# A change to a kernel

A Trainium2 kernel in Tile for eight cores. Each change is traced through the code before it is run; then its result is given, and at the end why.

## The reference

~~~python
import math
import jax, jax.numpy as jnp
from jax import lax
import numpy as np
D_MODEL = 2048
BATCH = 1
SEQ = 512
DEPTH = 1
CHUNK = 64
LEFT_CHUNKS = 8
BAND = LEFT_CHUNKS + 1
N_HEADS = 16
HEAD_DIM = 64
ATTN_WIDTH = N_HEADS * HEAD_DIM
MAX_REL = 128
POOL_WINDOWS = (2, 4, 8, 16)
N_POOL_GROUPS = len(POOL_WINDOWS)
POOL_WIDTH = D_MODEL // 2
POOL_GROUP = POOL_WIDTH // N_POOL_GROUPS
IN_WIDTH = 3 * ATTN_WIDTH + POOL_WIDTH + 2 * D_MODEL
D_FF = ((8 * D_MODEL + 3 * 256 - 1) // (3 * 256)) * 256
EPS = 1e-6
NEG_INF = -1e30
kernel_name = "hybrid_chunk_attn_pool_gated_block"
def rms_norm(x, g):
    xf = x.astype(jnp.float32)
    y = xf * lax.rsqrt(jnp.mean(xf * xf, axis=-1, keepdims=True) + EPS)
    return (y * g.astype(jnp.float32)).astype(x.dtype)
def chunked_rel_attention(q, k, v, rel_bias):
    B, S, _ = q.shape
    nc = S // CHUNK
    qc = q.reshape(B, nc, CHUNK, N_HEADS, HEAD_DIM)
    pad = ((0, 0), (LEFT_CHUNKS * CHUNK, 0), (0, 0))
    kp = jnp.pad(k, pad).reshape(B, nc + LEFT_CHUNKS, CHUNK, N_HEADS, HEAD_DIM)
    vp = jnp.pad(v, pad).reshape(B, nc + LEFT_CHUNKS, CHUNK, N_HEADS, HEAD_DIM)
    band_idx = jnp.arange(nc)[:, None] + jnp.arange(BAND)[None, :]
    kb = kp[:, band_idx].reshape(B, nc, BAND * CHUNK, N_HEADS, HEAD_DIM)
    vb = vp[:, band_idx].reshape(B, nc, BAND * CHUNK, N_HEADS, HEAD_DIM)
    scale = 1.0 / math.sqrt(HEAD_DIM)
    s = jnp.einsum('bnihd,bnjhd->bhnij', qc, kb).astype(jnp.float32) * scale
    i = jnp.arange(CHUNK)
    j = jnp.arange(BAND * CHUNK)
    dist = LEFT_CHUNKS * CHUNK + i[:, None] - j[None, :]
    rel_idx = jnp.clip(dist, -MAX_REL, MAX_REL) + MAX_REL
    bias = rel_bias.astype(jnp.float32)[:, rel_idx]
    key_pos = (jnp.arange(nc)[:, None] - LEFT_CHUNKS) * CHUNK + j[None, :]
    valid = key_pos >= 0
    s = s + bias[None, :, None]
    s = jnp.where(valid[None, None, :, None, :], s, NEG_INF)
    p = jax.nn.softmax(s, axis=-1).astype(v.dtype)
    o = jnp.einsum('bhnij,bnjhd->bnihd', p, vb)
    return o.reshape(B, S, ATTN_WIDTH)
def multiscale_pool(u, pool_w, pool_scale):
    B, S, _ = u.shape
    uf = u.astype(jnp.float32)
    cs = jnp.concatenate([jnp.zeros((B, 1, POOL_WIDTH), jnp.float32),
                          jnp.cumsum(uf, axis=1)], axis=1)
    t = jnp.arange(S)
    outs = []
    for g, w in enumerate(POOL_WINDOWS):
        sl = slice(g * POOL_GROUP, (g + 1) * POOL_GROUP)
        lo = jnp.maximum(t + 1 - w, 0)
        cnt = (t + 1 - lo).astype(jnp.float32)[None, :, None]
        mean = (cs[:, 1:, sl] - cs[:, lo, sl]) / cnt
        outs.append(mean - uf[..., sl])
    d = jnp.stack(outs, axis=2).astype(u.dtype)
    y = jnp.einsum('bsgc,gce->bsge', d, pool_w).reshape(B, S, POOL_WIDTH)
    return y * pool_scale
def swiglu(h, w_gate_up, w_down):
    gu = h @ w_gate_up
    gate, up = gu[..., :D_FF], gu[..., D_FF:]
    return (jax.nn.silu(gate) * up) @ w_down
def setup_float32(seed: int = 0) -> dict:
    key = jax.random.key(0)
    ks = jax.random.split(key, 16)
    f32 = jnp.float32
    def nrm(k, shape, fan_in):
        return jax.random.normal(k, shape, f32) * (fan_in ** -0.5)
    def gain(k, shape):
        return 1.0 + 0.02 * jax.random.normal(k, shape, f32)
    return {
        "x": jax.random.normal(ks[0], (BATCH, SEQ, D_MODEL), f32),
        "norm_mix": gain(ks[1], (DEPTH, D_MODEL)),
        "w_in": nrm(ks[2], (DEPTH, D_MODEL, IN_WIDTH), D_MODEL),
        "rel_bias": 0.1 * jax.random.normal(ks[3], (DEPTH, N_HEADS, 2 * MAX_REL + 1), f32),
        "pool_w": nrm(ks[4], (DEPTH, N_POOL_GROUPS, POOL_GROUP, POOL_GROUP), POOL_GROUP),
        "pool_scale": gain(ks[5], (DEPTH, POOL_WIDTH)),
        "w_branch_a": nrm(ks[6], (DEPTH, ATTN_WIDTH, D_MODEL), ATTN_WIDTH),
        "w_branch_b": nrm(ks[7], (DEPTH, POOL_WIDTH, D_MODEL), POOL_WIDTH),
        "w_out": nrm(ks[8], (DEPTH, D_MODEL, D_MODEL), D_MODEL),
        "norm_ffn": gain(ks[9], (DEPTH, D_MODEL)),
        "w_gate_up": nrm(ks[10], (DEPTH, D_MODEL, 2 * D_FF), D_MODEL),
        "w_down": nrm(ks[11], (DEPTH, D_FF, D_MODEL), D_FF),
        "norm_final": gain(ks[12], (D_MODEL,)),
    }
def reference_float32(x, norm_mix, w_in, rel_bias, pool_w, pool_scale, w_branch_a, w_branch_b,
              w_out, norm_ffn, w_gate_up, w_down, norm_final):
    a0 = 3 * ATTN_WIDTH
    a1 = a0 + POOL_WIDTH
    a2 = a1 + D_MODEL
    for l in range(DEPTH):
        h = rms_norm(x, norm_mix[l])
        z = h @ w_in[l]
        q = z[..., :ATTN_WIDTH]
        k = z[..., ATTN_WIDTH:2 * ATTN_WIDTH]
        v = z[..., 2 * ATTN_WIDTH:a0]
        u = z[..., a0:a1]
        gate_a = jax.nn.sigmoid(z[..., a1:a2])
        gate_b = jax.nn.sigmoid(z[..., a2:])
        y_a = chunked_rel_attention(q, k, v, rel_bias[l])
        y_b = multiscale_pool(u, pool_w[l], pool_scale[l])
        merged = gate_a * (y_a @ w_branch_a[l]) + gate_b * (y_b @ w_branch_b[l])
        x = x + merged @ w_out[l]
        x = x + swiglu(rms_norm(x, norm_ffn[l]), w_gate_up[l], w_down[l])
    return rms_norm(x, norm_final)
_drawn_inputs = setup_float32
def setup_float32(seed=0):
    import zlib
    import numpy as np
    out = dict(_drawn_inputs(seed))
    spreads = {}
    factors = {'norm_mix': 5.199,
     'rel_bias': 8.0,
     'pool_scale': 5.705,
     'norm_ffn': 14.193,
     'norm_final': 8.448}
    for name, (base, spread) in spreads.items():
        noise = np.random.default_rng([zlib.crc32(name.encode()), seed]).standard_normal(out[name].shape)
        drawn = base * np.exp(spread * noise) if base else spread * noise
        out[name] = __import__('jax').numpy.asarray(drawn.astype(out[name].dtype))
    for name, factor in factors.items():
        out[name] = (out[name] * factor).astype(out[name].dtype)
    return out
def setup_inputs():
    return {k: jnp.asarray(v).astype(jnp.bfloat16) for k, v in setup_float32(0).items()}
def reference(**inputs):
    out = reference_float32(**{k: v.astype(jnp.float32) for k, v in inputs.items()})
    return jax.tree.map(lambda v: v.astype(jnp.bfloat16), out)
~~~

## The kernel

This version passes the check below. Lines that stand in the diff are not repeated here, as marked.

~~~python
import math
from contextlib import ExitStack
import ml_dtypes
import numpy as np
import concourse.bass as bass
import concourse.tile as tile
from concourse import mybir
BF = mybir.dt.bfloat16
F32 = mybir.dt.float32
ACT = mybir.ActivationFunctionType
ALU = mybir.AluOpType
AX = mybir.AxisListType
ALL = ("core_a", "core_b", "hbm")
GROUPS = [list(range(8))]
D = 2048
S = 512
FF = 5632
FFC = 704
EPS = 1e-6
def input_shard_spec():
    return {
        "w_branch_a": (None, None, ALL),
        "w_branch_b": (None, None, ALL),
        "w_out": (None, None, ALL),
# ... lines 25 to 32 stand in the diff
            n = min(t + 1, w)
            for s in range(max(0, t + 1 - w), t + 1):
                band[g, s, 0, t] += 1.0 / n
                band[g, s, 1, t] += 1.0 / w
            band[g, t, 0, t] -= 1.0
# ... lines 38 to 49 stand in the diff
    out = outs[0][0]
    pid = nc.partition_id(engines=[mybir.EngineType.SP])
    es = ExitStack()
    with es:
        cp = es.enter_context(tc.sbuf_pool(name="cp", bufs=1))
        wp = es.enter_context(tc.sbuf_pool(name="wp", bufs=1))
        rp = es.enter_context(tc.sbuf_pool(name="rp", bufs=1))
        sp = es.enter_context(tc.sbuf_pool(name="sp", bufs=2))
        ps = es.enter_context(tc.psum_pool(name="ps", bufs=1))
        def mm_ps(nm="mm"):
# ... lines 60 to 69 stand in the diff
        nc.gpsimd.affine_select(out=ident, in_=ident, compare_op=ALU.is_equal, fill=0.0, base=0, pattern=[[-1, 128]],
                                channel_multiplier=1)
        wa = wp.tile([128, 8, 256], BF, name="wa")
# ... lines 73 to 79 stand in the diff
        mpay = [rp.tile([128, 512], BF, name=f"mpay{h}") for h in range(2)]
        xpay = [rp.tile([128, 516], BF, name=f"xpay{h}") for h in range(2)]
        Rb = cp.tile([128, 512], F32, name="Rb")
        R2b = cp.tile([128, 512], F32, name="R2b")
        rcol = cp.tile([128, 4], F32, name="rcol")
        tg = cp.tile([128, 2, 4, 256], BF, name="tg")
        x1 = [cp.tile([128, 2, 256], BF, name=f"x1_{h}") for h in range(2)]
        aT = [cp.tile([128, 6, 256], BF, name=f"aT{h}") for h in range(2)]
        gv = cp.tile([16, 128], BF, name="gv")
        gv2 = cp.tile([10, 128], BF, name="gv2")
        gT = cp.tile([128, 26], F32, name="gT")
        gfin = cp.tile([128, 256], BF, name="gfin")
# ... lines 92 to 97 stand in the diff
        s1p = s1.enter_context(tc.sbuf_pool(name="s1p", bufs=1))
        xT = s1p.tile([128, 16, 512], BF, name="xT")
        win = s1p.tile([128, 16, 1024], BF, name="win")
        qk = s1p.tile([128, 2, 512], BF, name="qk")
        vu = s1p.tile([128, 4, 256], BF, name="vu")
# ... lines 103 to 109 stand in the diff
        xr = [s1p.tile([128, 2048], BF, name=f"xr{t}", tag="xr", bufs=2) for t in range(4)]
        wb = s1p.tile([128, 8, 256], BF, name="wb")
        dp = es.enter_context(tc.tile_pool(name="dp", bufs=1, space=bass.MemoryType.DRAM))
        rbd = dp.tile([2, 512], BF, name="rbd")
        ld = nc.sync.dma_start
        lda = nc.scalar.dma_start
        def wcols(k0, n, ks=slice(0, 16)):
            return w_in[128 * ks.start:128 * ks.stop, bass.ds(pid * n + k0, n)].rearrange("(k p) n -> p k n", p=128)
        def loads_a():
            lda(out=gv[:], in_=ins["norm_mix"][0].rearrange("(k p) -> k p", p=128))
            for c in (0, 1024):
                ld(out=xr[0][:, c:c + 1024], in_=x[0:128, c:c + 1024])
            ld(out=xr[1][:], in_=x[128:256, :])
            ld(out=rbx[:, 0:257], in_=rb[bass.ds(pid * 2, 2), :])
            for k in range(0, 16, 4):
                ld(out=win[:, k:k + 4, 512:768], in_=wcols(4096, 256, slice(k, k + 4)))
            for k in range(0, 16, 8):
                ld(out=win[:, k:k + 8, 768:1024], in_=wcols(6144, 256, slice(k, k + 8)))
        def loads_b():
            nc.vector.tensor_copy(rfar[:], rbx[:, 256:257])
            nc.vector.tensor_scalar(rbx[:, 0:257], rbx[:, 0:257], rfar[:], 8.0, op0=ALU.subtract, op1=ALU.mult)
# ... lines 131 to 146 stand in the diff
            ld(out=gv2[0:8, :], in_=ins["pool_scale"][0].rearrange("(k p) -> k p", p=128))
            ld(out=gv2[8:10, :], in_=ins["norm_ffn"][0, bass.ds(pid * 256, 256)].rearrange("(k p) -> k p", p=128))
            ld(out=wb[:], in_=ins["w_branch_b"][0].rearrange("(k p) n -> p k n", p=128))
            ld(out=wa[:], in_=ins["w_branch_a"][0].rearrange("(k p) n -> p k n", p=128))
        wguv = ins["w_gate_up"][0]
        def load_gu(pieces):
            for c0, f0, w, k0, k1 in pieces:
                nc.gpsimd.memset(wgu[0:1, k0:k0 + 1, c0:c0 + 1], 0.0)
            for c0, f0, w, k0, k1 in pieces:
                ld(out=wgu[:, k0:k1, c0:c0 + w],
                   in_=wguv[k0 * 128:k1 * 128, bass.ds(pid * FFC + f0, w)].rearrange("(k p) n -> p k n", p=128))
        GA = [(0, 0, 704, k, k + 4) for k in range(0, 16, 4)]
        UP = [(768, FF, 640, k, k + 4) for k in range(0, 16, 4)]
        UL = [(704, FF + 640, 64, 0, 16)]
        mm = nc.tensor.matmul
        def rstd(dst, ss):
            nc.vector.tensor_scalar(dst, ss, 1.0 / D, EPS, op0=ALU.mult, op1=ALU.add)
            nc.gpsimd.tensor_tensor(dst, dst, mhalf[:, 0:dst.shape[-1]], ALU.pow)
        def rows_rep(cols):
            rxs = []
            for c in cols:
                hi = sp.tile([128, 128], BF, name="rxh", bufs=4)
                lo = sp.tile([128, 128], BF, name="rxl", bufs=4)
                nc.vector.tensor_copy(hi[:], c.to_broadcast([128, 128]))
                nc.vector.tensor_tensor(lo[:], c.to_broadcast([128, 128]), hi[:], ALU.subtract)
                rxs.append((hi, lo))
            return rxs
        def rows_bcast(dst, rxs):
            p = mm_ps("rbc")
            for i, (hi, lo) in enumerate(rxs):
                for n, rx in enumerate((hi, lo)):
                    mm(p[:, 128 * i:128 * (i + 1)], lhsT=rx[:], rhs=ident, start=(n == 0), stop=(n == 1))
            nc.vector.tensor_copy(dst, p[:, 0:256])
        def bc3(ap2, n):
            return ap2.unsqueeze(1).to_broadcast([128, n, ap2.shape[-1]])
        def warmup():
            p = mm_ps("warm")
            for _ in range(7):
                mm(p[:], lhsT=warm[:, 0:128], rhs=warm[:], start=True, stop=True)
        def gains(c0, gv):
            n = gv.shape[0]
            p = tr_ps("gtr")
            nc.tensor.transpose(p[:, 0:n], gv[:], ident[0:n, 0:n])
            nc.vector.tensor_copy(gT[:, c0:c0 + n], p[:, 0:n])
        def xpose(t, b):
            p = ps.tile([128, 1024], BF, tag="mm", bufs=6, name="xtr")
            for j in range(8):
                k = 8 * b + j
                nc.tensor.transpose(p[:, 128 * j:128 * (j + 1)], xr[t][:, 128 * k:128 * (k + 1)], ident)
            return p
        def xpose_dve(p, t, b, j):
            k = 8 * b + j
            g = gmix[:, k:k + 4].unsqueeze(2).to_broadcast([128, 4, 128])
            nc.vector.tensor_tensor(xT[:, k:k + 4, 128 * t:128 * (t + 1)],
                                    p[:, 128 * j:128 * j + 512].rearrange("p (k t) -> p k t", k=4), g, ALU.mult)
        def xpose_act(p, t, b):
            for j in range(8):
                k = 8 * b + j
                nc.scalar.activation(xT[:, k, 128 * t:128 * (t + 1)], p[:, 128 * j:128 * j + 128], ACT.Copy,
                                     scale=gmix[:, k:k + 1])
        def xstat(t):
            ss = sp.tile([128, 1], F32, name="ss")
            if t == 3:
                s2 = sp.tile([128, 2], F32, name="ss3", bufs=1)
                for i in range(2):
                    xv = xr[t][:, 1024 * i:1024 * i + 1024]
                    nc.vector.scalar_tensor_tensor(aT[i][:, 0:4, :].rearrange("p j t -> p (j t)"), xv, 1.0, xv,
                                                   op0=ALU.mult, op1=ALU.mult, accum_out=s2[:, i:i + 1])
                nc.vector.tensor_tensor(ss[:], s2[:, 0:1], s2[:, 1:2], ALU.add)
            else:
                nc.scalar.activation(sqj, xr[t][:], ACT.Square, accum_out=ss[:])
            rstd(rcol[:, t:t + 1], ss[:])
        def rb_half(hf):
            rows_bcast(Rb[:, 256 * hf:256 * hf + 256], rows_rep([rcol[:, 2 * hf + i:2 * hf + i + 1] for i in range(2)]))
        def proj(p, hf, c0, m, ks=range(16)):
            tk = slice(256 * hf, 256 * hf + 256)
            for k in ks:
                mm(p[:, 256 * m:256 * m + 256], lhsT=win[:, k, c0 + 128 * m:c0 + 128 * m + 128], rhs=xT[:, k, tk],
# ... lines 225 to 236 stand in the diff
            for k in range(16):
                c0 = 512 + 256 * ab + 128 * m
                mm(p[:, 0:256], lhsT=win[:, k, c0:c0 + 128], rhs=xT[:, k, tk], start=(k == 0), stop=(k == 15))
            return p
        def gate_evac(p, hf, ab, m):
            z = sp.tile([128, 256], F32, name="zg0", tag="zf")
            nc.vector.tensor_tensor(z[:], p[:, 0:256], Rb[:, 256 * hf:256 * hf + 256], ALU.mult)
            nc.scalar.activation(tg[:, hf, 2 * ab + m, :], z[:], ACT.Tanh, scale=0.5)
        Ps, PTs = {}, {}
        def scores(t):
            P = Ps[t] = s1p.tile([128, 2, 512], BF, name="P", bufs=2)
            nk = 128 * (t + 1)
            sps = []
            for h in range(2):
                s = mm_ps("sp")
                sps.append(s)
                hp = slice(64 * h, 64 * h + 64)
                mm(s[:, 0:nk], lhsT=qk[hp, 0, 128 * t:128 * t + 128], rhs=qk[hp, 1, 0:nk], start=True, stop=False)
            for h in range(2):
                s = sps[h]
                if t >= 1:
                    mm(s[:, nk - 256:nk - 128], lhsT=han[:, h, 1, :], rhs=anti, start=False, stop=False)
                mm(s[:, nk - 128:nk], lhsT=han[:, h, 0, :], rhs=anti, start=False, stop=True)
                mx = sp.tile([128, 1], F32, name="mx")
                nc.vector.tensor_reduce(mx[:], s[:, 0:nk], AX.X, ALU.max)
                nb = sp.tile([128, 1], F32, name="nb")
                nc.vector.tensor_scalar(nb[:], mx[:], -0.125, None, op0=ALU.mult)
                sm = sp.tile([128, 1], F32, name="sm")
                nc.scalar.activation(P[:, h, 0:nk], s[:, 0:nk], ACT.Exp, bias=nb[:], scale=0.125, accum_out=sm[:])
                rs = sp.tile([128, 1], F32, name="rs")
                nc.vector.reciprocal(rs[:], sm[:])
                nc.vector.tensor_scalar(P[:, h, 0:nk], P[:, h, 0:nk], rs[:], None, op0=ALU.mult)
        def ptrans(t):
            P = Ps[t]
            nk = 128 * (t + 1)
            pt = tr_ps("ptr")
            for h in range(2):
                for j in range(t + 1):
                    nc.tensor.transpose(pt[:, 512 * h + 128 * j:512 * h + 128 * j + 128], P[:, h, 128 * j:128 * j + 128], ident)
            PT = PTs[t] = s1p.tile([128, 2, 512], BF, name="PT", bufs=2)
            nc.vector.tensor_copy(PT[:, :, 0:nk], pt[:].rearrange("p (h k) -> p h k", h=2)[:, :, 0:nk])
        def pv(yp, t):
            PT = PTs[t]
            c0 = 128 * (t % 2)
            for h in range(2):
                for j in range(t + 1):
                    mm(yp[64 * h:64 * h + 64, c0:c0 + 128], lhsT=vu[:, j, 64 * h:64 * h + 64],
                       rhs=PT[:, h, 128 * j:128 * j + 128], start=(j == 0), stop=(j == t))
            mm(yp[:, 256 + c0:256 + c0 + 128], lhsT=vu[:, t, 128:256], rhs=band[:, 0 if t == 0 else 1, :],
               start=True, stop=(t == 0))
            if t >= 1:
                mm(yp[:, 256 + c0:256 + c0 + 128], lhsT=vu[:, t - 1, 128:256], rhs=band[:, 2, :], start=False, stop=True)
        def y_evac(yp, hf):
            nc.scalar.activation(ypay[hf][:], yp[:], ACT.Copy)
# ... lines 291 to 299 stand in the diff
            for a in range(2):
                for e in range(2):
                    mm(p[:, 256 * a:256 * a + 256], lhsT=pwT[:, e, 256 * g + 128 * a:256 * g + 128 * a + 128],
                       rhs=wb[:, 2 * g + e, :], start=(e == 0), stop=(e == 1))
            nc.scalar.activation(wc[:, 2 * g:2 * g + 2, :], p[:].rearrange("p (a n) -> p a n", a=2), ACT.Copy)
        def merge(hf):
            for m in range(2):
                pa, pb = mm_ps("pa"), mm_ps("pb")
                for k in range(8):
                    mm(pa[:, 0:256], lhsT=wa[:, k, 128 * m:128 * m + 128], rhs=yall[hf][:, k, 0:256], start=(k == 0), stop=(k == 7))
                for k in range(8):
                    mm(pb[:, 0:256], lhsT=wc[:, k, 128 * m:128 * m + 128], rhs=yall[hf][:, k, 256:512], start=(k == 0), stop=(k == 7))
                t1 = sp.tile([128, 256], F32, name="t1", tag="zf")
                t2 = sp.tile([128, 256], F32, name="t2", tag="zf")
                nc.vector.scalar_tensor_tensor(t1[:], tg[:, hf, m, :], 1.0, pa[:, 0:256], op0=ALU.add, op1=ALU.mult)
                nc.vector.scalar_tensor_tensor(t2[:], tg[:, hf, 2 + m, :], 1.0, pb[:, 0:256], op0=ALU.add, op1=ALU.mult)
                nc.vector.tensor_tensor(mpay[hf][:, 256 * m:256 * m + 256], t1[:], t2[:], ALU.add)
        def wout(hf):
# ... lines 318 to 344 stand in the diff
        def ffn_bcast(hf, r2):
            rows_bcast(R2b[:, 256 * hf:256 * hf + 256], r2)
        def gu_mm(hf, p, c, c0):
            for k in range(16):
                mm(p[:, c:c + 256], lhsT=wgu[:, k, c0:c0 + 128], rhs=xall[hf][:, k // 2, 256 * (k % 2):256 * (k % 2) + 256],
                   start=(k == 0), stop=(k == 15))
        def gu_last_mm(hf):
            p = mm_ps("gup")
            gu_mm(hf, p, 0, 640)
            return p
        def gu_last_evac(hf, p):
            tk = slice(256 * hf, 256 * hf + 256)
            z = sp.tile([128, 256], F32, name="zf5", tag="zf")
            nc.vector.tensor_tensor(z[:], p[:, 0:256], R2b[:, tk], ALU.mult)
            s = sp.tile([128, 256], F32, name="sf5", tag="sf")
            nc.scalar.activation(s[64:128, :], z[0:64, :], ACT.Silu)
            nc.vector.tensor_tensor(aT[hf][64:128, 5, :], s[64:128, :], z[64:128, :], ALU.mult)
        def gu_part(hf, j, p, gu):
            gu_mm(hf, p, 256 * gu, gu * 768 + 128 * j)
        def gu_tile_mm(hf, j):
            p = mm_ps("gup")
            for gu in range(2):
                gu_part(hf, j, p, gu)
            return p
        def gu_tile_evac(hf, j, p):
            tk = slice(256 * hf, 256 * hf + 256)
            z = sp.tile([128, 2, 256], F32, name="zf")
            nc.vector.tensor_tensor(z[:], p[:].rearrange("p (m t) -> p m t", m=2), bc3(R2b[:, tk], 2), ALU.mult)
            s = sp.tile([128, 256], F32, name="sf")
            nc.scalar.activation(s[:], z[:, 0, :], ACT.Silu)
            nc.vector.tensor_tensor(aT[hf][:, j, :], s[:], z[:, 1, :], ALU.mult)
        def gu_tile(hf, j):
            gu_tile_evac(hf, j, gu_tile_mm(hf, j))
        MAN = {mybir.EngineType.PE, mybir.EngineType.Pool, mybir.EngineType.Activation, mybir.EngineType.SP}
        with tc.manual_schedule(engines=MAN | {mybir.EngineType.DVE}):
            nc.scalar.activation(mpay[0][:, 0:1], warm[:, 0:1], ACT.Copy)
            loads_a()
            warmup()
            gains(0, gv)
            px = {}
            for t in range(2):
                for b in range(2):
                    px[t, b] = xpose(t, b)
            for j in (0, 4):
                for t in range(2):
                    xpose_dve(px[t, 0], t, 0, j)
            for t in range(2):
                xpose_act(px[t, 1], t, 1)
            loads_b()
            xstat(0)
            xstat(1)
# ... lines 396 to 404 stand in the diff
            rb_half(0)
            for ab in range(2):
                for m in range(2):
                    gate_evac(gp[ab][m], 0, ab, m)
            for h in range(2):
                nc.vector.memset(han[0:64, h, 0, 0:64], -1e30)
            p = mm_ps("qkp")
# ... lines 412 to 434 stand in the diff
                y_evac(yp, 0)
# ... lines 436 to 442 stand in the diff
                gains(16, gv2)
                fold_scale()
                vu_mm(2)
# ... lines 446 to 461 stand in the diff
                yp = mm_ps("yp")
                pv(yp, 2)
# ... lines 464 to 488 stand in the diff
                for j in range(2):
                    gu_part(0, j, pg[j], 0)
                ffn_bcast(0, r2)
                gu_last_evac(0, pl)
                sq = wout(1)
                gu_part(0, 0, pg[0], 1)
                gu_tile_evac(0, 0, pg[0])
                x_stats(1, sq)
                bcast(5, xall[1][:], xpay[1][:], xall[1][:])
                nc.gpsimd.memset(wdn[0:1, 0:41:8, 0:1], 0.0)
                nc.gpsimd.memset(wdn[64:65, 40:41, 0:1], 0.0)
                wdv = ins["w_down"][0]
                wd5 = wdv.rearrange("(c r) n -> r c n", c=8)
                for j in range(5):
                    ld(out=wdn[:, 8 * j:8 * j + 8, :], in_=wd5[128 * j:128 * j + 128, :, :])
                for e in range(2):
                    ld(out=wdn[64 * e:64 * e + 64, 40:44, :], in_=wd5[640:704, e::2, :])
                gu_part(0, 1, pg[1], 1)
                gu_tile_evac(0, 1, pg[1])
        def down_mm(t, c0, w):
            hf, i = t // 2, t % 2
            p = mm_ps("dn")
            tk = slice(128 * i, 128 * i + 128)
            for j in range(6):
                for c in range(8 if j < 5 else 4):
                    if j < 5:
                        lt = actall[hf][:, c, 256 * j + 128 * i:256 * j + 128 * i + 128]
                    else:
                        lt = hx[hf][:, 2 * c, tk]
                    mm(p[:, 0:w], lhsT=lt, rhs=wdn[:, 8 * j + c, c0:c0 + w], start=(j == 0 and c == 0), stop=(j == 5 and c == 3))
                if j == 0:
# ... lines 520 to 536 stand in the diff
                return cc.remote_dma_broadcast_einops(actall[hf][:, :, 512 * i:min(512 * i + 512, 1280)],
                                                      aT[hf][:, 2 * i:min(2 * i + 2, 5), :].rearrange("p j t -> p (j t)"),
                                                      remote_sem=cc.sems[hf], repeat="R p f -> S p R f")
            def send_last(hf):
                inc = cc.remote_dma_broadcast_einops(hx[hf][0:64, :, :], aT[hf][64:128, 5, :], remote_sem=cc.sems[2 + hf],
                                                     repeat="R p f -> S p R f")
                cc.wait_inc(cc.sems[2 + hf], inc, acquire=[hx[hf][:]])
                ld(out=hx[hf][64:128, 0::2, :], in_=hx[hf][0:64, 1::2, :])
# ... lines 545 to 564 stand in the diff
                for j in (2, 3):
                    gu_tile(0, j)
                r2 = ffn_rows(1)
                inc += send_act(0, 1)
                gu_tile(0, 4)
                inc += send_act(0, 2)
                cc.wait_inc(cc.sems[0], inc, acquire=[actall[0][:]])
                pl = gu_last_mm(1)
                ffn_bcast(1, r2)
                gu_last_evac(1, pl)
                send_last(1)
                inc = 0
                for i in range(3):
                    for j in range(2 * i, min(2 * i + 2, 5)):
                        gu_tile(1, j)
                    inc += send_act(1, i)
                cc.wait_inc(cc.sems[1], inc, acquire=[actall[1][:]])
            with tc.manual_schedule(engines={mybir.EngineType.PE, mybir.EngineType.Pool, mybir.EngineType.DVE,
# ... lines 583 to 601 stand in the diff
~~~

## The check

Each version is built for the chip and then run in the instruction-level simulator with its race detector on. The run must end, and the outputs must be finite and agree with the reference within bounds. A version can fail by a data race, a semaphore race, a deadlock, NaN or inf, wrong values, a read of memory that it has not written, or a refusal by the build. The simulator fills memory that was never written with NaN and refuses most reads of bytes that still belong to an earlier tile. Tile gives a tile its slot at its first write; tiles of one tag take their slots in the order in which the code first writes them, while other ready work may be reordered; a deadlock over slots is found when the kernel is built.

## Change 1, to the kernel above

~~~diff
--- before.py
+++ after.py
@@ -25,8 +25,6 @@
         "w_down": (None, None, ALL),
     }
 def _consts():
-    ident = np.eye(128)
-    cb = np.concatenate([np.fliplr(ident), 2.0 * ident, np.ones((128, 2))], axis=1).astype(ml_dtypes.bfloat16)
     band = np.zeros((4, 128, 3, 128), np.float32)
     for g, w in enumerate((2, 4, 8, 16)):
         for t in range(128):
@@ -38,12 +36,10 @@
             band[g, t, 1, t] -= 1.0
             for s in range(t + 1 - w, 0):
                 band[g, 128 + s, 2, t] += 1.0 / w
-    return cb, band.reshape(4 * 128, 384).astype(ml_dtypes.bfloat16)
+    return band.reshape(4 * 128, 384).astype(ml_dtypes.bfloat16)
 def kernel(tc, ins, outs):
     nc = tc.nc
-    cb_np, band_np = _consts()
-    cb_d = nc.inline_tensor(cb_np, name="c_bf")
-    band_d = nc.inline_tensor(band_np, name="c_band")
+    band_d = nc.inline_tensor(_consts(), name="c_band")
     x = ins["x"][0]
     w_in = ins["w_in"][0]
     rb = ins["rel_bias"][0]
@@ -60,10 +56,10 @@
             return ps.tile([128, 512], F32, tag="mm", bufs=6, name=nm)
         def tr_ps(nm="tr"):
             return ps.tile([128, 1024], BF, tag="tr", bufs=2, name=nm)
-        cb = cp.tile([128, 258], BF, name="cb")
-        anti = cb[:, 0:128]
-        ident2 = cb[:, 128:256]
-        ones = cb[:, 256:257]
+        anti_t = cp.tile([128, 128], BF, name="anti")
+        anti = anti_t[:]
+        ones_t = cp.tile([128, 2], BF, name="ones")
+        ones = ones_t[:, 0:1]
         ident_t = cp.tile([128, 128], BF, name="ident")
         ident = ident_t[:]
         nc.gpsimd.memset(ident, 1.0)
@@ -73,7 +69,7 @@
         wc = wp.tile([128, 8, 256], BF, name="wc")
         wo = wp.tile([128, 16, 256], BF, name="wo")
         wgu = wp.tile([128, 16, 2 * FFC], BF, name="wgu")
-        mall = [rp.tile([128, 8, 516], BF, name=f"mall{h}") for h in range(2)]
+        mall = [rp.tile([128, 8, 520], BF, name=f"mall{h}") for h in range(2)]
         xall = [rp.tile([128, 8, 516], BF, name=f"xall{h}") for h in range(2)]
         yall = xall
         ypay = [rp.tile([128, 512], BF, name=f"ypay{h}") for h in range(2)]
@@ -92,6 +88,10 @@
         gmix, psc, gffn = gT[:, 0:16], gT[:, 16:24], gT[:, 24:26]
         mhalf = cp.tile([128, 2], F32, name="mhalf")
         nc.gpsimd.memset(mhalf[:], -0.5)
+        nc.gpsimd.memset(anti, 1.0)
+        nc.gpsimd.affine_select(out=anti, in_=anti, compare_op=ALU.is_equal, fill=0.0, base=-127, pattern=[[1, 128]],
+                                channel_multiplier=1)
+        nc.gpsimd.memset(ones_t[:], 1.0)
         warm = cp.tile([128, 512], BF, name="warm")
         nc.vector.memset(warm[:], 1.0)
         s1 = es.enter_context(ExitStack())
@@ -103,7 +103,7 @@
         han = s1p.tile([128, 2, 2, 128], BF, name="han")
         band = s1p.tile([128, 3, 128], BF, name="band")
         pwT = s1p.tile([128, 2, 1024], BF, name="pwT")
-        xo = cp.tile([128, 4, 256], BF, name="xo")
+        xo = cp.tile([128, 2, 512], BF, name="xo")
         rbx = ypay[1][0:2, :]
         rfar = s1p.tile([2, 1], F32, name="rfar")
         sqj = wc[:].rearrange("p k n -> p (k n)")
@@ -131,16 +131,17 @@
             nc.vector.memset(rbx[:, 257:512], 0.0)
             ld(out=rbd[:], in_=rbx)
             ld(out=win[:, :, 0:128], in_=wcols(0, 128))
-            ld(out=cb[:], in_=cb_d[:, :])
             src = rbd[0:1, 1:129]
             for h in range(2):
                 ld(out=han[:, h], in_=bass.AP(tensor=src.tensor, offset=src.offset + 512 * h, ap=[[1, 128], [128, 2], [1, 128]]))
             for k in range(0, 16, 8):
                 ld(out=win[:, k:k + 8, 128:256], in_=wcols(1024, 128, slice(k, k + 8)))
-            nc.sync.dma_start_transpose(out=xT[:, :, 256:512], in_=x[256:512, :])
+            for b in range(2):
+                nc.sync.dma_start_transpose(out=xT[:, 8 * b:8 * b + 8, 256:512], in_=x[256:512, 1024 * b:1024 * b + 1024])
             for n, c0 in enumerate((2048, 3072)):
                 ld(out=win[:, :, 256 + n * 128:384 + n * 128], in_=wcols(c0, 128))
             nc.sync.dma_start_transpose(out=pwT[:], in_=ins["pool_w"][0].rearrange("g c e -> (g c) e"))
+            nc.sync.dma_start_transpose(out=xo[:], in_=x[:, bass.ds(pid * 256, 256)])
             ld(out=band[:], in_=band_d[bass.ds((pid // 2) * 128, 128), :].rearrange("p (a t) -> p a t", a=3))
             ld(out=xr[2][:], in_=x[256:384, :])
             ld(out=xr[3][:], in_=x[384:512, :])
@@ -225,12 +226,18 @@
                    start=(k == 0), stop=(k == 15))
         def qk_evac(p, hf):
             tk = slice(256 * hf, 256 * hf + 256)
+            if hf == 1:
+                for m in range(2):
+                    nc.vector.tensor_tensor(qk[:, m, tk], p[m][:, 0:256], Rb[:, tk], ALU.mult)
+                return
             nc.vector.tensor_tensor(qk[:, :, tk], p[:].rearrange("p (m t) -> p m t", m=2), bc3(Rb[:, tk], 2), ALU.mult)
-        def vu_mm(t):
-            p = mm_ps("vup")
-            for k in range(16):
+        def vu_mm(t, ks=range(16), p=None):
+            p = p or mm_ps("vup")
+            for k in ks:
                 mm(p[:, 0:256], lhsT=xT[:, k, 128 * t:128 * t + 128], rhs=win[:, k, 256:512], start=(k == 0), stop=(k == 15))
-            nc.scalar.activation(vu[:, t, :], p[:, 0:256], ACT.Copy, scale=rcol[:, t:t + 1])
+            if ks[-1] == 15:
+                nc.scalar.activation(vu[:, t, :], p[:, 0:256], ACT.Copy, scale=rcol[:, t:t + 1])
+            return p
         def gate_mm(hf, ab, m):
             p = mm_ps("gp")
             tk = slice(256 * hf, 256 * hf + 256)
@@ -291,9 +298,9 @@
         def fold_scale():
             for k in range(8):
                 nc.vector.tensor_scalar(wb[:, k, :], wb[:, k, :], psc[:, k:k + 1], None, op0=ALU.mult)
-        def gain_half(hf):
+        def gain_half(hf, b):
             tk = slice(256 * hf, 256 * hf + 256)
-            for k in range(16):
+            for k in range(8 * b, 8 * b + 8):
                 nc.vector.tensor_scalar(xT[:, k, tk], xT[:, k, tk], gmix[:, k:k + 1], None, op0=ALU.mult)
         def fold_mm(g):
             p = mm_ps("wcp")
@@ -318,27 +325,24 @@
             sq = sp.tile([128, 2, 256], BF, name="sq1", bufs=1)
             for m in range(2):
                 p = mm_ps("op")
-                c = slice(256 * m, 256 * m + 256)
                 for k in range(16):
                     mm(p[:, 0:256], lhsT=wo[:, k, 128 * m:128 * m + 128],
-                       rhs=mall[hf][:, k // 2, 256 * (k % 2):256 * (k % 2) + 256], start=(k == 0), stop=False)
-                for i in range(2):
-                    mm(p[:, 128 * i:128 * i + 128], lhsT=xo[:, 2 * hf + i, 128 * m:128 * m + 128], rhs=ident2,
-                       start=False, stop=(i == 1))
-                nc.scalar.activation(sq[:, m, :], p[:, 0:256], ACT.Square, scale=0.5)
-                nc.vector.tensor_scalar(xpay[hf][:, c], p[:, 0:256], 0.5, gffn[:, m:m + 1], op0=ALU.mult, op1=ALU.mult)
-                nc.vector.tensor_scalar(x1[hf][:, m, :], p[:, 0:256], 0.5, None, op0=ALU.mult)
+                       rhs=mall[hf][:, k // 2, 256 * (k % 2):256 * (k % 2) + 256], start=(k == 0), stop=(k == 15))
+                z = sp.tile([128, 256], F32, name="zx", tag="zf")
+                nc.vector.scalar_tensor_tensor(z[:], p[:, 0:256], 0.5, xo[:, m, 256 * hf:256 * hf + 256], op0=ALU.mult, op1=ALU.add)
+                nc.scalar.activation(sq[:, m, :], z[:], ACT.Square)
+                nc.vector.tensor_scalar(xpay[hf][:, 256 * m:256 * m + 256], z[:], gffn[:, m:m + 1], None, op0=ALU.mult)
+                nc.vector.tensor_copy(x1[hf][:, m, :], z[:])
             return sq
         def x_stats(hf, sq):
             p = mm_ps("ssp")
             for i in range(2):
                 for m in range(2):
                     mm(p[:, i:i + 1], lhsT=sq[:, m, 128 * i:128 * i + 128], rhs=ones, start=(m == 0), stop=(m == 1))
-            nc.vector.tensor_copy(xpay[hf][:, 512:514], p[:, 0:2])
-            nc.vector.tensor_tensor(xpay[hf][:, 514:516], p[:, 0:2], xpay[hf][:, 512:514], ALU.subtract)
+            nc.vector.tensor_copy(xpay[hf][:, 512:516].bitcast(F32), p[:, 0:2])
         def ffn_rows(hf):
             ss = sp.tile([128, 2], F32, name="ss2")
-            nc.vector.tensor_reduce(ss[:], xall[hf][:, :, 512:516].rearrange("p r (l t) -> p t r l", l=2), AX.XY, ALU.add)
+            nc.vector.tensor_reduce(ss[:], xall[hf][:, :, 512:516].bitcast(F32).rearrange("p r t -> p t r"), AX.X, ALU.add)
             r2 = sp.tile([128, 2], F32, name="r2")
             rstd(r2[:], ss[:])
             return rows_rep([r2[:, i:i + 1] for i in range(2)])
@@ -396,9 +400,10 @@
             gp = []
             for ab in range(2):
                 pp = [mm_ps("gp") for m in range(2)]
-                for k in (0, 8):
+                ks = 4 if ab == 0 else 8
+                for k in range(0, 16, ks):
                     for m in range(2):
-                        for kk in range(k, k + 8):
+                        for kk in range(k, k + ks):
                             c0 = 512 + 256 * ab + 128 * m
                             mm(pp[m][:, 0:256], lhsT=win[:, kk, c0:c0 + 128], rhs=xT[:, kk, 0:256], start=(kk == 0), stop=(kk == 15))
                 gp.append(pp)
@@ -412,23 +417,27 @@
             for m in range(2):
                 proj(p, 0, 0, m)
             qk_evac(p, 0)
-            gain_half(1)
-            scores(0)
-            scores(1)
-            pqk = mm_ps("qkp")
-            for m in range(2):
-                proj(pqk, 1, 0, m)
+            pqk = [mm_ps("qkp") for m in range(2)]
+            for b in range(2):
+                gain_half(1, b)
+                for k in range(8 * b, 8 * b + 8):
+                    for m in range(2):
+                        mm(pqk[m][:, 0:256], lhsT=win[:, k, 128 * m:128 * m + 128], rhs=xT[:, k, 256:512], start=(k == 0), stop=(k == 15))
+                if b == 0:
+                    scores(0)
+                    scores(1)
         with tc.collective(replica_groups=GROUPS, sems=6,
                            shared_outs=[b[:] for b in (*mall, *xall)]) as cc:
             def bcast(i, dst, src, whole):
                 inc = cc.remote_dma_broadcast_einops(dst, src, remote_sem=cc.sems[i], repeat="R p f -> S p R f")
                 cc.wait_inc(cc.sems[i], inc, acquire=[whole])
             with tc.manual_schedule(engines=MAN):
-                pg10 = gate_mm(1, 0, 0)
+                pg = [gate_mm(1, 0, m) for m in range(2)]
                 vu_mm(0)
                 ptrans(0)
+                vu1 = vu_mm(1, range(8))
                 ptrans(1)
-                vu_mm(1)
+                vu_mm(1, range(8, 16), vu1)
                 yp = mm_ps("yp")
                 pv(yp, 0)
                 pv(yp, 1)
@@ -436,7 +445,6 @@
                 bcast(0, yall[0][:, :, 0:512], ypay[0][:], yall[0][:])
                 nc.gpsimd.memset(wo[0:1, 0:1, 0:1], 0.0)
                 ld(out=wo[:], in_=ins["w_out"][0].rearrange("(k p) n -> p k n", p=128))
-                ld(out=xo[:], in_=x[:, bass.ds(pid * 256, 256)].rearrange("(t p) n -> p t n", p=128))
                 load_gu(UL + GA[:1])
                 xstat(2)
                 xstat(3)
@@ -446,16 +454,15 @@
                 vu_mm(3)
                 rb_half(1)
                 qk_evac(pqk, 1)
-                gate_evac(pg10, 1, 0, 0)
+                for m in range(2):
+                    gate_evac(pg[m], 1, 0, m)
+                scores(2)
                 for g in range(4):
                     fold_mm(g)
-                scores(2)
+                scores(3)
                 merge(0)
                 bcast(2, mall[0][:, :, 0:512], mpay[0][:], mall[0][:])
                 load_gu(GA[1:3])
-                scores(3)
-                p = gate_mm(1, 0, 1)
-                gate_evac(p, 1, 0, 1)
                 ptrans(2)
                 p = gate_mm(1, 1, 0)
                 ptrans(3)
@@ -464,25 +471,26 @@
                 pv(yp, 3)
                 y_evac(yp, 1)
                 bcast(1, yall[1][:, :, 0:512], ypay[1][:], yall[1][:])
-                load_gu(GA[3:] + UP[:1])
+                load_gu(GA[3:])
                 gate_evac(p, 1, 1, 0)
                 sq = wout(0)
                 p = gate_mm(1, 1, 1)
                 x_stats(0, sq)
                 bcast(4, xall[0][:], xpay[0][:], xall[0][:])
-                load_gu(UP[1:2])
+                load_gu(UP[:1])
                 gate_evac(p, 1, 1, 1)
                 merge(1)
                 bcast(3, mall[1][:, :, 0:512], mpay[1][:], mall[1][:])
-                load_gu(UP[2:])
+                load_gu(UP[1:])
                 ld(out=gfin[:], in_=ins["norm_final"][bass.ds(pid * 256, 256)].unsqueeze(0).to_broadcast([128, 256]))
                 s1.close()
                 s2p = es.enter_context(tc.sbuf_pool(name="s2p", bufs=1, reuse_waits="tile"))
                 wdn = s2p.tile([128, 44, 256], BF, name="wdn")
                 actall = [s2p.tile([128, 8, 1280], BF, name=f"actall{h}") for h in range(2)]
                 hx = [s2p.tile([128, 8, 256], BF, name=f"hx{h}") for h in range(2)]
-                xfp = [s2p.tile([128, 258], BF, name=f"xfp{t}") for t in range(4)]
-                xf = [mall[t // 2][:, :, 258 * (t % 2):258 * (t % 2) + 258] for t in range(4)]
+                xfp = [s2p.tile([128, 260], BF, name=f"xfp{t}") for t in range(4)]
+                xw = [258, 258, 258, 260]
+                xf = [mall[t // 2][:, :, 258 * (t % 2):258 * (t % 2) + xw[t]] for t in range(4)]
                 r2 = ffn_rows(0)
                 pl = gu_last_mm(0)
                 pg = [mm_ps("gup") for j in range(2)]
@@ -520,17 +528,15 @@
                     for m in range(w // 128):
                         mm(p[:, 128 * m:128 * m + 128], lhsT=x1[hf][:, c0 // 128 + m, tk], rhs=ident, start=False, stop=False)
             return p
-        def down_evac(t, p, c0, w):
-            ss = sp.tile([128, 1], F32, name="ssf", bufs=3)
+        def down_evac(t, p, c0, w, s, eps):
+            ss = xfp[t][:, s:s + 2].bitcast(F32)
             x2 = s2p.tile([128, 256], F32, name="x2", bufs=2)
             sj = s2p.tile([128, 256], BF, name="sqf", bufs=2)
             nc.vector.tensor_copy(x2[:, 0:w], p[:, 0:w])
-            nc.vector.scalar_tensor_tensor(sj[:, 0:w], x2[:, 0:w], 1.0 / D, x2[:, 0:w], op0=ALU.mult, op1=ALU.mult, accum_out=ss[:])
+            nc.vector.scalar_tensor_tensor(sj[:, 0:w], x2[:, 0:w], 1.0 / D, x2[:, 0:w], op0=ALU.mult, op1=ALU.mult, accum_out=ss)
             (nc.gpsimd if t == 3 else nc.vector).tensor_tensor(xfp[t][:, c0:c0 + w], x2[:, 0:w], gfin[:, c0:c0 + w], ALU.mult)
-            return ss
-        def down_stats(t, ss, more):
-            nc.vector.tensor_scalar(xfp[t][:, 256:257], ss[:], more, None, op0=ALU.add)
-            nc.vector.scalar_tensor_tensor(xfp[t][:, 257:258], ss[:], more, xfp[t][:, 256:257], op0=ALU.add, op1=ALU.subtract)
+            if eps:
+                nc.vector.tensor_scalar(ss, ss, EPS / 8, None, op0=ALU.add)
         with tc.collective(replica_groups=GROUPS, sems=8,
                            shared_outs=[b[:] for b in (*actall, *hx, *mall)]) as cc:
             def send_act(hf, i):
@@ -545,20 +551,22 @@
             def send(t, c0, c1, acc=0):
                 inc = cc.remote_dma_broadcast_einops(xf[t][:, :, c0:c1], xfp[t][:, c0:c1], remote_sem=cc.sems[4 + t],
                                                      repeat="R p f -> S p R f")
-                if c1 == 258:
+                if c1 == xw[t]:
                     cc.wait_inc(cc.sems[4 + t], inc + acc, acquire=[xf[t]])
                 return inc
             def token_scale(t):
                 r = sp.tile([128, 1], F32, name="rf")
-                nc.vector.tensor_reduce(r[:], xf[t][:, :, 256:258], AX.XY, ALU.add)
+                nc.vector.tensor_reduce(r[:], xf[t][:, :, 256:xw[t]].bitcast(F32), AX.XY, ALU.add)
                 nc.gpsimd.tensor_tensor(r[:], r[:], mhalf[:, 0:1], ALU.pow)
                 return r
             def store(t, r):
                 o = xall[t % 2][:].rearrange("p r n -> p (r n)")[:, 2048 * (t // 2):2048 * (t // 2) + 2048]
-                for h in range(2):
-                    oh = o[:, 1024 * h:1024 * h + 1024]
-                    nc.vector.tensor_scalar(oh.rearrange("p (r n) -> p r n", r=4), xf[t][:, 4 * h:4 * h + 4, 0:256], r[:], None, op0=ALU.mult)
-                    (nc.sync if h == 0 else nc.scalar).dma_start(out=out[128 * t:128 * t + 128, 1024 * h:1024 * h + 1024], in_=oh)
+                r0 = 0
+                for i, n in enumerate((1, 2, 2, 3) if t == 3 else (4, 4)):
+                    oh = o[:, 256 * r0:256 * (r0 + n)]
+                    nc.vector.tensor_scalar(oh.rearrange("p (r n) -> p r n", r=n), xf[t][:, r0:r0 + n, 0:256], r[:], None, op0=ALU.mult)
+                    (nc.sync, nc.scalar)[i % 2].dma_start(out=out[128 * t:128 * t + 128, 256 * r0:256 * (r0 + n)], in_=oh)
+                    r0 += n
             with tc.manual_schedule(engines=MAN):
                 send_last(0)
                 inc = send_act(0, 0)
@@ -583,19 +591,16 @@
                                              mybir.EngineType.Activation}):
                 for t in range(3):
                     p = down_mm(t, 0, 256)
-                    ss = down_evac(t, p, 0, 256)
-                    down_stats(t, ss, EPS / 8)
+                    down_evac(t, p, 0, 256, 256, True)
                     send(t, 0, 258)
                     if t < 2:
                         store(t, token_scale(t))
                 p = down_mm(3, 0, 128)
-                ssa = down_evac(3, p, 0, 128)
-                nc.vector.tensor_scalar(ssa[:], ssa[:], EPS / 8, None, op0=ALU.add)
+                down_evac(3, p, 0, 128, 256, True)
                 inc = send(3, 0, 128)
                 r2 = token_scale(2)
                 p = down_mm(3, 128, 128)
-                ssb = down_evac(3, p, 128, 128)
-                down_stats(3, ssb, ssa[:])
-                send(3, 128, 258, inc)
+                down_evac(3, p, 128, 128, 258, False)
+                send(3, 128, 260, inc)
                 store(2, r2)
                 store(3, token_scale(3))
~~~

### Trace

1. Inventory.
- Constants: `cb` goes. `anti_t` and `ones_t` are built by Pool, and `ident2` disappears.
- `mall` rows grow from 516 to 520 elements. `xo` becomes `[128, 2, 512]`, loaded by a transposing DMA.
- The `xT` transpose is split in two.
- `qk_evac`, `vu_mm` and `gain_half` take halves. `pqk` becomes two PSUM tiles, interleaved with `scores(0)` and `scores(1)`.
- `wout` adds `xo` on DVE through a new `zf` tile. `x_stats`, `ffn_rows`, `down_evac` and `token_scale` carry fp32 statistics by `bitcast(F32)`.
- `xfp` is 260 wide and `xw` gives the widths. `store(3)` uses pieces 1, 2, 2, 3.
- The gate, scores and `load_gu` order moves.

2. Constants. `affine_select` has base -127, channel multiplier 1 and pattern `[1, 128]`, so it keeps 1.0 where p + j = 127. Row 0 keeps column 127 and row 127 keeps column 0, which is `np.fliplr(ident)`. `ones_t` is set to 1.0 in both columns and read in column 0. Readers of `ident2` were only in `wout`, and those lines are removed.

3. Does `xo` hold the right values? The input `x[:, bass.ds(pid * 256, 256)]` is 512 rows by 256 columns. Output `[128, 2, 512]` gives xo[p, m, t] = x[t, 256 pid + 128 m + p], the layout `pwT` already uses for its 1024 by 256 source. The new read `xo[:, m, 256 * hf:256 * hf + 256]` has channels on partitions, like `p[:, 0:256]`. The Trainium skill's "DMA: Bandwidth & Descriptors" asks for HWDGE issue, 2-byte data, an SBUF destination and sizes in sixteens. SP, bf16, `xo` and 512 x 256 meet these. All the transposes are on SP, so they form one stream.

4. Split `xT` transpose. Half b writes k = 8b to 8b+7, columns 256:512, from model columns 1024b onward. Together they cover k = 0..15 once, and `gain_half(1, b)` scales exactly the same eight k. The second half's gain therefore touches each block once, before the b = 1 matmuls read it.

5. Does the interleave stall or run out of PSUM? The tag `mm` has 6 slots. After `qk_evac(p, 0)` the earlier tiles have their readers. `pqk[0]` and `pqk[1]` take two, `scores(0)` two, `scores(1)` two: six in all. DVE is manual in this block: gain 0, scores 0, scores 1, gain 1. PE order is pqk k 0..7, scores, pqk k 8..15. Each PE part needs only DVE work placed before it, so no cycle forms.

6. Can the accumulation group of `pqk` be cleared midway? Its first matmul has `start=(k == 0)`, and the two m halves sit in two separate banks. The `scores` tiles have banks of their own. No other `start` falls on those bits between k = 7 and k = 8. The same holds for `vu1`, opened by `vu_mm(1, range(8))` and resumed after `ptrans(1)`, which uses tag `tr`. `ks[-1]` is 7 on the first call and 15 on the second, so one evacuation follows.

7. Slots in the collective block. `pqk` holds 2 and `pg` holds 2, leaving 2. `vu_mm(0)` takes one, `vu1` one, and `yp` follows an ACT evacuation of `vu_mm(0)`. `vu_mm(2)`, `vu_mm(3)` and the `rbc` tile each need one at a time, and rotate by evacuations earlier in ACT or DVE code. `qk_evac(pqk, 1)` and the two `gate_evac` calls then free four. `scores(2)` comes after `qk_evac(pqk, 1)`, so its keys are written.

8. `P` and `PT` have two slots. `scores(2)` takes P0's slot, whose reader `ptrans(0)` is earlier on PE. `scores(3)` takes P1's slot after `ptrans(1)`. `PT` 2 and 3 follow `pv(yp, 0)` and `pv(yp, 1)`. Moving `scores(3)` before `merge(0)` waits on nothing later.

9. New `zf` users. In code order: gate z for (1,1,0), `zx` m = 0, `zx` m = 1, gate z for (1,1,1), then `merge(1)`. Each `zx` is read by ACT Square and two DVE operations directly after it, and needs the `wout(0)` matmuls, which need `mall[0]` from `bcast(2, ...)` and the loaded `wo`. No reader needs a later `zf` tile. The value is 0.5 p + x, equal to the old 0.5 (p + 2x). It takes one PSUM tensor and one SBUF tensor, as DVE allows.

10. fp32 statistics. `xpay[:, 512:516]` starts at byte 1024, and holds two fp32. `xall` rows are 1032 bytes, a multiple of 4. The view `p r t -> p t r` reduced over X sums eight cores for each of two token tiles, matching `ss` `[128, 2]`. Writer and reader use the same bytes.

11. Final statistics. `mall` rows are 1040 bytes. Tile 1 has its sum at element 258 + 256 = 514, byte 1028, aligned. Tile 3 spans 258:518, inside 520, and tile 2 ends at 258, so they do not overlap. For t = 3 the first half writes 256:258 with EPS/8 added and the second writes 258:260 without. The XY reduction over eight cores and two values adds EPS once. For t < 3 the width is 2, one fp32 per core.

12. Semaphores of `send`. `send(3, 0, 128)` has c1 = 128, not 260, so it returns its increment without a wait. `send(3, 128, 260, inc)` equals `xw[3]` and waits for the sum. Tiles 0 to 2 send to 258 and match `xw`. All 260 columns are written before: 0:128 and 128:256 by Pool, the rest by DVE.

13. Could the raw fp32 halves, moved as bf16, matter? A low half can look like a bf16 NaN. The printed remote calls copy `xpay` and `xfp` without arithmetic, source and destination both bf16, and both consumers read the bytes back as F32. No arithmetic sees the halves. Whether a checker inspects a copy's payload is not shown by any line, so this stays a residual risk.

14. Remaining places. `store(3)` pieces start at r0 = 0, 1, 3, 5 and end at 8, covering 2048 columns on alternating queues. `load_gu` still issues UL, GA 0, GA 1–2, GA 3, UP 0, UP 1–3: every piece once. The `mall` growth is 128 bytes per partition, and the removed `cb` gives back more than `anti_t` and `ones_t` take, before padding.

15. Weighing. No race, cycle, uncovered byte or wrong index was found. The riskiest new access is the packed fp32 statistic crossing cores inside a bf16 payload. It is closed by `xf[t][:, :, 256:xw[t]].bitcast(F32)`, which reads the very bytes that `xfp[t][:, s:s + 2].bitcast(F32)` wrote. The dynamic-offset transpose comes second. The forecast is a pass.

Verdict before the run: it passes the check (chance of passing: 77 in 100).

### Result

The version produced NaN or inf.

~~~text
concourse.bass_interp.WorkerFailure: Worker process crashed during simulation: 2 (exit code 1), 4 (exit code 1), 5 (exit code 1), 7 (exit code 1)
Worker 2 raised bass_rust.NonfiniteError: xpay0_129 has 3 nan elements, 0.004542151162790698%
(The other workers' errors are in this exception's `raised`, and on stderr.)
~~~

## Trying a fix

Step 13 named it: of `xpay0`'s 66048 bf16 elements (128 x 516) 3, or 0.00454 %, are NaN, which fits low halves of its fp32 sums. As long as it is sent as bf16, the payload must be finite as bf16, so here each sum is sent as a bf16 value and a bf16 remainder, in `xpay` and likewise `xfp`.

~~~diff
--- before.py
+++ after.py
@@ -340,8 +340,9 @@
                 for m in range(2):
                     mm(p[:, i:i + 1], lhsT=sq[:, m, 128 * i:128 * i + 128], rhs=ones, start=(m == 0), stop=(m == 1))
-            nc.vector.tensor_copy(xpay[hf][:, 512:516].bitcast(F32), p[:, 0:2])
+            nc.vector.tensor_copy(xpay[hf][:, 512:514], p[:, 0:2])
+            nc.vector.tensor_tensor(xpay[hf][:, 514:516], p[:, 0:2], xpay[hf][:, 512:514], ALU.subtract)
         def ffn_rows(hf):
             ss = sp.tile([128, 2], F32, name="ss2")
-            nc.vector.tensor_reduce(ss[:], xall[hf][:, :, 512:516].bitcast(F32).rearrange("p r t -> p t r"), AX.X, ALU.add)
+            nc.vector.tensor_reduce(ss[:], xall[hf][:, :, 512:516].rearrange("p r (l t) -> p t r l", l=2), AX.XY, ALU.add)
             r2 = sp.tile([128, 2], F32, name="r2")
             rstd(r2[:], ss[:])
@@ -530,12 +531,13 @@
             return p
         def down_evac(t, p, c0, w, s, eps):
-            ss = xfp[t][:, s:s + 2].bitcast(F32)
+            ss = sp.tile([128, 1], F32, name="ssf", bufs=3)
             x2 = s2p.tile([128, 256], F32, name="x2", bufs=2)
             sj = s2p.tile([128, 256], BF, name="sqf", bufs=2)
             nc.vector.tensor_copy(x2[:, 0:w], p[:, 0:w])
-            nc.vector.scalar_tensor_tensor(sj[:, 0:w], x2[:, 0:w], 1.0 / D, x2[:, 0:w], op0=ALU.mult, op1=ALU.mult, accum_out=ss)
+            nc.vector.scalar_tensor_tensor(sj[:, 0:w], x2[:, 0:w], 1.0 / D, x2[:, 0:w], op0=ALU.mult, op1=ALU.mult, accum_out=ss[:])
             (nc.gpsimd if t == 3 else nc.vector).tensor_tensor(xfp[t][:, c0:c0 + w], x2[:, 0:w], gfin[:, c0:c0 + w], ALU.mult)
-            if eps:
-                nc.vector.tensor_scalar(ss, ss, EPS / 8, None, op0=ALU.add)
+            more = EPS / 8 if eps else 0.0
+            nc.vector.tensor_scalar(xfp[t][:, s:s + 1], ss[:], more, None, op0=ALU.add)
+            nc.vector.scalar_tensor_tensor(xfp[t][:, s + 1:s + 2], ss[:], more, xfp[t][:, s:s + 1], op0=ALU.add, op1=ALU.subtract)
         with tc.collective(replica_groups=GROUPS, sems=8,
                            shared_outs=[b[:] for b in (*actall, *hx, *mall)]) as cc:
@@ -557,5 +559,5 @@
             def token_scale(t):
                 r = sp.tile([128, 1], F32, name="rf")
-                nc.vector.tensor_reduce(r[:], xf[t][:, :, 256:xw[t]].bitcast(F32), AX.XY, ALU.add)
+                nc.vector.tensor_reduce(r[:], xf[t][:, :, 256:xw[t]], AX.XY, ALU.add)
                 nc.gpsimd.tensor_tensor(r[:], r[:], mhalf[:, 0:1], ALU.pow)
                 return r
~~~

Every element sent is now a true bf16 number, and the reductions add value and remainder over eight cores, with EPS counted once. Tile 3 sums two pairs per core, so width 260 stays. The `ssf` slots return about 96 bytes per partition, less than the removal of `cb` freed net of the `mall` growth. The part after the first `xpay` broadcast has not yet been shown to run; a hidden fault there is the main risk. A pass is likely. Chance of passing: 86 in 100.

The patched version passed the check.

The run confirms that sums sent as a bf16 value and a bf16 remainder pass; the patched version was not run on a chip. The patch cures the fault that the check reports, since the payload now holds numbers, not raw halves. It gives up the packed fp32 statistics and brings back the extra DVE operations in `x_stats` and after the sum of squares in `down_evac`. The `xfp` hunks were not tested alone, so a failure there is not proven. No further place needs mending.

## Why change 1 failed

The rule that decides the case comes from the message and the passing run: an operand that a remote copy reads under a float dtype must hold no NaN or inf in that dtype, whatever its reader makes of the bytes. The message names the tensor and not the instruction. Its percentage is taken over all 66048 elements, which is the operand `xpay[0][:]` of `bcast(4, ...)` and not the four columns that `x_stats` writes, so the send as the place of the check is inferred. Before the change, the remainder that `x_stats` wrote by subtraction kept every element a finite bf16 number.

In the Trainium skill's "DMA: Bandwidth & Descriptors" a copy is a plain memcpy, and a cast needs differing dtypes; here both sides are bf16. On a chip the bytes would arrive intact, so only the checker objects.

The trace in hindsight. Step 13 reached the place and let it go: "Whether a checker inspects a copy's payload is not shown by any line, so this stays a residual risk." The check's text lists NaN or inf as a failure of the run, and the send's operands were typed bf16. The step also treated a NaN as merely possible. With 254 of the 65536 bf16 patterns NaN, 2 low halves × 128 partitions × 8 cores × 2 payloads give about 16 if the low bits are arbitrary, so one was almost certain.

Step 15 then claimed the packed statistic "is closed by `xf[t][:, :, 256:xw[t]].bitcast(F32)`". That line proves only that the bytes are read back as they were written; it says nothing of the bf16 view that the copy takes in between. Steps 10 and 11 check alignment and indices correctly, but look only at the F32 ends. The final-statistics `send` had the same exposure, but no run reached a failure there.

To carry over. When fp32 values are packed into a bf16 buffer that is then sent, check the dtype under which every carrier instruction reads the buffer, and count how many low halves could be NaN or inf patterns; a bf16 value and a bf16 remainder keep every element that is sent a finite number.
